# A change to a kernel

A Trainium2 kernel in raw Bass. Each change is traced through the code before it is run; then its result is given, and at the end why.

## The inputs

From the reference program:

~~~python
D_MODEL = 1024
BATCH = 1
SEQ = 256
DEPTH = 2
D_FF = 2816
N_EVEN = (DEPTH + 1) // 2
N_ODD = DEPTH // 2
N_ADA = 9
EPS = 1e-6
NEG_INF = -1e30
Q_BLOCK = 128
CONV_WIDTH = 512
CONV_GROUPS = 8
CONV_TAPS = 3
MLA_HEADS = 8
MLA_NOPE = 64
MLA_ROPE = 32
MLA_V = 64
Q_LORA = 256
KV_LORA = 128
ROPE_THETA = 10000.0
HY_IN = 3 * CONV_WIDTH + Q_LORA + KV_LORA + MLA_ROPE
HY_MIX = CONV_WIDTH + MLA_HEADS * MLA_V
NSA_HEADS = 16
NSA_KV_HEADS = 2
NSA_GROUP = NSA_HEADS // NSA_KV_HEADS
NSA_DK = 64
CMP_BLOCK = 32
CMP_STRIDE = 16
CMP_HID = 128
SLC_BLOCK = 64
N_SEL = 8
WINDOW = 512
FORCE_SCORE = 1e4
NSA_KV_W = 2 * NSA_KV_HEADS * NSA_DK
NSA_IN = NSA_HEADS * NSA_DK + 3 * NSA_KV_W + 3 * NSA_HEADS
N_MIXERS = 2
CONV_WIDTH_2 = 31
N_HEADS = 8
HEAD_DIM = 64
QK_WIDTH = N_HEADS * 2 * HEAD_DIM
V_WIDTH = N_HEADS * 2 * HEAD_DIM
RMS_EPS = 1e-6
SUBLN_EPS = 1e-5
LN_EPS = 1e-5
N_CONV_LAYERS = (DEPTH + 1) // 2
N_ATTN_LAYERS = DEPTH // 2
_drawn_inputs = setup_inputs
def setup_inputs(seed=0):
    out = dict(first_inputs(seed))
    for name, value in second_inputs(seed + 1).items():
        if name != "x":
            out[name + "_2"] = value
    return out
def setup_inputs(seed=0):
    import zlib
    import numpy as np
    out = dict(_drawn_inputs(seed))
    spreads = {}
    factors = {'norm_g': 3.615,
     'hy_q_norm': 8.0,
     'hy_kv_norm': 8.0,
     'nsa_cmp_pe': 21.264,
     'nsa_gate_b': 23.262,
     'attn_lambda_q1_2': 6.694,
     'attn_lambda_q2_2': 3.944,
     'conv_b_pw1_2': 2.667,
     'conv_ln_b_2': 2.809}
    for name, (base, spread) in spreads.items():
        noise = np.random.default_rng([zlib.crc32(name.encode()), seed]).standard_normal(out[name].shape)
        drawn = base * np.exp(spread * noise) if base else spread * noise
        out[name] = __import__('jax').numpy.asarray(drawn.astype(out[name].dtype))
    for name, factor in factors.items():
        out[name] = (out[name] * factor).astype(out[name].dtype)
    return out
~~~

## The kernel

This version passes the check below. Parts that the changes do not touch are left out, as marked.

~~~python
import math
from contextlib import ExitStack
from itertools import groupby
import numpy as np
import concourse.bass as bass
from concourse import mybir
F32 = mybir.dt.float32
F32R = mybir.dt.float32r
BF16 = mybir.dt.bfloat16
I32 = mybir.dt.int32
ALU = mybir.AluOpType
ACT = mybir.ActivationFunctionType
AXX = mybir.AxisListType.X
P = 128
T = 256
TT = T // P
D = 1024
# ... lines 18 to 20 left out
NSTEP = FF // STEP
# ... lines 22 to 36 left out
    at = 0
# ... lines 38 to 49 left out
NCMP = (T - 32) // 16 + 1
# ... lines 51 to 70 left out
def program(nc, x_in, pos_in, vec_in, con_in, ada_in, stream_in, out):
    ctx = ExitStack()
    with ctx:
        def sb(name, shape, dt=F32):
            return ctx.enter_context(nc.sbuf_tensor(name, shape, dt))
        def ps(name, shape):
            return ctx.enter_context(nc.psum_tensor(name, shape, F32))
        def sem(name):
            return ctx.enter_context(nc.semaphore(name))
# ... lines 80 to 85 left out
        hf = sb("hf", [P, KD, T])
# ... lines 87 to 89 left out
        gf = sb("gf", [P, 2 * T])
# ... lines 91 to 96 left out
        var = sb("var", [P, 8])
# ... lines 98 to 113 left out
        small = sb("small", [P, 208])
        hid = sb("hid", [P, 2, 2 * NCMP])
        qT = sb("qT", [P, KD, T])
        kT = sb("kT", [P, KD, T])
        vt = sb("vt", [P, TT, D])
        ot = sb("ot", [P, TT, D])
        pr = sb("pr", [P, 3, 2 * T])
        pT = sb("pT", [P, 2, 2 * T])
        nmax = sb("nmax", [P, 4, 4])
# ... lines 123 to 128 stand in the diff
        N = ps("N", [P, 512])
        x_loaded = sem("x_loaded")
        vec_loaded = sem("vec_loaded")
        con_loaded = sem("con_loaded")
        pos_loaded = sem("pos_loaded")
        raw_in = [sem(f"raw_in{s}") for s in range(3)]
# ... lines 135 to 175 left out
        p_ready = sem("p_ready")
        t_ready = sem("t_ready")
        pt_ready = sem("pt_ready")
        pv_done = sem("pv_done")
        o_read = sem("o_read")
        sqrt_ready = sem("sqrt_ready")
        yg_ready = sem("yg_ready")
# ... lines 183 to 188 stand in the diff
        cmp_hi = sem("cmp_hi")
        cmp_in = sem("cmp_in")
        hid_ready = sem("hid_ready")
        kt_zeroed = sem("kt_zeroed")
        gate_in = sem("gate_in")
        gate_ready = sem("gate_ready")
# ... lines 195 to 215 left out
        for n in range(6):
            layer, j = divmod(n, 3)
# ... lines 218 to 221 left out
        for n in range(6):
            layer, j = divmod(n, 3)
            plan.append(("norm", 6 + n))
            plan.append([("ffn", 4 + 2 * layer + j // 2), ("conformer",) if layer == 0 else ("diff",)][j == 1])
            plan.append(("add", 6 + n))
        plan.append(("end",))
        NSLAB = sum({"ffn": 3 * NSTEP, "hybrid": 14, "nsa": 16, "conformer": 12, "diff": 16}.get(kind, 0)
# ... lines 229 to 242 left out
        def ada_chunks(buf):
# ... lines 244 to 246 left out
            return [t[:, 2 * k:2 * k + 2, :].rearrange("p a b -> p (a b)") for t in
                    (kT[:, :, :], vt[:, :, :].rearrange("p a (b t) -> p (a b) t", t=T)) for k in range(KD // 2)]
        def first_bank(q):
            return [y_bank(2), AB[:, 0, :], AB[:, 1, :], y_bank(3)][q]
        LEAD = {"mla": 1, "nsa": 2, "diff": 1}
        DIFF_SLABS = [4 * part + j for j in range(4) for part in range(3)] + [12, 13, 14, 15]
        def score_bank(g, lead):
            b = g % (lead + 1)
            return Y[:, 2 * b:2 * b + 2, :].rearrange("p k t -> p (k t)") if b < 2 else AB[:, 0, :]
        def turn_bank(G):
            return Y[:, 4 + 2 * (G % 2):6 + 2 * (G % 2), :].rearrange("p k t -> p (k t)")
        def out_bank(bt):
            return M if bt % 2 == 0 else N
        cu = ada_raw[:, 1, 0:4 * (T + 2)].rearrange("p (k t) -> p k t", k=4)
        kz = ada_raw[:, 0, :].rearrange("p (h m t) -> p h m t", h=8, m=2)
        upad = ada_raw[:, 0, 0:KD * (T + 30)].rearrange("p (k t) -> p k t", k=KD)
        cos_, sin_ = ot[:, 1, 512:768], ot[:, 1, 768:1024]
        blocks = [hf[:, 2 * kv:2 * kv + 2, :].rearrange("p k t -> p (k t)")[:, 0:32 * NCMP] for kv in range(2)]
# ... lines 265 to 270 stand in the diff
            gs = []
            for t in range(TT):
                for h in range(0, 8, 2):
                    nk = (t + 1) * P
                    gs.append(dict(
                        units=[(qT[0:96, h + u, t * P:(t + 1) * P], kT[0:96, h + u, 0:nk],
                                [(t * P, ident_b[:, :], causal_b[:, :])]) for u in range(2)],
                        nk=nk, room=T, tiles=t + 1, batch=t, scale=1.0, sums=h,
                        pv=[((h + u) * 64, [vt[:, j, (h + u) * 64:(h + u + 1) * 64] for j in range(t + 1)])
                            for u in range(2)]))
            return gs
        def nsa_groups():
            gs, bt = [], 0
            for t in range(TT):
                for g in range(2):
                    for branch in range(3):
                        if branch == 0:
                            for h in range(0, 8, 4):
# ... lines 289 to 294 left out
                                gs.append(dict(units=us, nk=NCMP, room=P, tiles=1, batch=bt, sums=h,
                                               pv=[((h + u) * 64, [vcz[0:NCMP, g * 64:(g + 1) * 64]])
                                                   for u in range(4)]))
                        else:
                            nk = (t + 1) * P
                            for h in range(0, 8, 2):
# ... lines 301 to 307 left out
                                gs.append(dict(units=us, nk=nk, room=T, tiles=t + 1, batch=bt, sums=h,
                                               pv=[((h + u) * 64, [vt[:, j, at:at + 64] for j in range(t + 1)])
                                                   for u in range(2)]))
                        bt += 1
            return gs
        def diff_groups():
            gs = []
            for pair in range(4):
                for t in range(TT):
                    for h in (2 * pair, 2 * pair + 1):
                        gs.append(dict(
# ... lines 319 to 327 stand in the diff
        DEFERRED = (6, 8, 9, 11)
        def pre_gain(n):
            l, j = divmod(n - 6, 3)
            return v("mix_pre", l * KD, KD) if j == 1 else v("ffn_pre", (2 * l + j // 2) * KD, KD)
        def y_bank(b):
# ... lines 333 to 344 left out
        def _(sp):
# ... lines 346 to 359 left out
            def begin():
                sp.dma_start(vec[:, :], vec_in).then_inc(vec_loaded, 16)
                load_ada(0, 0, None)
                for n, to in enumerate((kT[:, :, :].rearrange("p k t -> p (k t)"),
                                        vt[:, :, :].rearrange("p a b -> p (a b)"))):
                    sp.dma_start(to, ada_in[1, :, n * SLAB:(n + 1) * SLAB]).then_inc(ada_in_[2], 16)
                sp.dma_start(x[:, :, :], x_in).then_inc(x_loaded, 16)
                sp.dma_start(hf[:, :, :].rearrange("p k t -> p (k t)")[:, 0:NCON], con_in).then_inc(con_loaded, 16)
# ... lines 368 to 418 left out
        def _(pe):
# ... lines 420 to 462 left out
            def sums(parts, ones_):
# ... lines 464 to 511 left out
            def by_chunk(banks):
                js = [c.take("slab") for _ in banks]
                for k in range(KD):
                    wait_h(k)
                    for j, bank in zip(js, banks):
                        s_ = j % 3
                        if k == 0:
                            pe.wait_ge(lo_done[s_], j // 3 + 1)
# ... lines 520 to 524 left out
                        if k == KD - 1:
                            mm.then_inc(used[s_], 1)
# ... lines 527 to 536 left out
            def ffn(f):
                q0, n_ada = ADA_FFN.get(f, (0, 0))
                g0 = c.take("g", NSTEP)
# ... lines 540 to 548 left out
                pe.wait_ge(glo_done, g0 + 1)
                down(ring[2][0], first=True)
                def steps(lo_i, hi_i, ada):
                    with pe.Fori(lo_i, hi_i) as i:
# ... lines 553 to 555 left out
                        pe.wait_ge(gf_done, i + g0)
# ... lines 557 to 560 left out
                        pe.wait_ge(glo_done, i + g0)
# ... lines 562 to 569 left out
                pe.wait_ge(glo_done, g0 + NSTEP)
# ... lines 571 to 578 left out
            def result(*readers):
                o = c.take("res")
                old = c.setdefault("hist", [])
                if o >= 2:
                    for s_, n_ in old[o - 2]:
                        pe.wait_ge(s_, n_)
# ... lines 585 to 613 left out
            def turn(n_chunks):
                for m in range(n_chunks // 2):
                    bank = result((h_ready, c["h"] + KD - n_chunks + 2 * m + 2))
                    for cc in range(2):
                        for t in range(TT):
                            at = (2 * m + cc) * P
                            mm = nc.tensor.transpose(bank[:, cc * T + t * P:cc * T + (t + 1) * P],
                                                     ot[:, t, at:at + P], ident[:, :])
                    mm.then_inc(turned, 1)
            keys_read, values_read = {}, {}
            def attention(groups, lead, beside=None):
                g0 = c.take("grp", len(groups))
                b0 = c.take("batch", groups[-1]["batch"] + 1)
                def scores(g):
                    G, gr = g0 + g, groups[g]
                    if "keys" in gr:
                        pe.wait_ge(read_act, keys_read[gr["keys"]])
                    if g > lead:
                        pe.wait_ge(p_ready, G - lead)
                    for u, (q_ap, k_ap, bias) in enumerate(gr["units"]):
                        out_ = score_bank(g, lead)[:, u * gr["room"]:u * gr["room"] + gr["nk"]]
                        nc.tensor.matmul(out_, q_ap, k_ap, start=True, stop=not bias)
                        for i, (b_at, l_ap, r_ap) in enumerate(bias):
                            mm = nc.tensor.matmul(out_[:, b_at:b_at + r_ap.shape[-1]], l_ap, r_ap, start=False,
                                                  stop=(i == len(bias) - 1))
# ... lines 639 to 649 stand in the diff
                                                     ident[:, :])
                            n += 1
                    mm.then_inc(t_ready, 1)
                def values(g):
                    G, gr = g0 + g, groups[g]
                    pe.wait_ge(pt_ready, G + 1)
                    if "values" in gr:
                        pe.wait_ge(read_act, values_read[gr["values"]])
                    bt = b0 + gr["batch"]
                    if bt >= 2:
                        pe.wait_ge(o_read, bt - 1)
                    n = 0
                    for out_at, vs in gr["pv"]:
                        out_ = out_bank(bt)[:, out_at:out_at + vs[0].shape[-1]]
                        for t, v_ap in enumerate(vs):
                            rows_ = v_ap.shape[0]
                            mm = nc.tensor.matmul(out_, pT[0:rows_, G % 2, n * P:(n + 1) * P], v_ap, start=(t == 0),
                                                  stop=(t == len(vs) - 1))
                            n += 1
                    mm.then_inc(pv_done, 1)
                for s_ in range(len(groups) + lead + 1):
                    if s_ < len(groups):
                        scores(s_)
                    if beside and s_ in beside:
                        beside[s_]()
                    if lead <= s_ < len(groups) + lead:
                        transposes(s_ - lead)
                    if s_ > lead:
                        values(s_ - lead - 1)
            def hybrid():
# ... lines 680 to 716 left out
                pe.wait_ge(o_read, c["batch"])
                turn(4)
                out_product()
            def nsa():
# ... lines 721 to 752 left out
                pe.wait_ge(o_read, c["batch"])
# ... lines 754 to 776 left out
            def diff():
# ... lines 778 to 806 left out
                def turn_pair(pair):
                    pe.wait_ge(ot_ready, pair + 1)
# ... lines 809 to 817 left out
                def keys(pair):
# ... lines 819 to 825 left out
                def values(pair):
# ... lines 827 to 830 left out
                beside = {4 * (pair - 1) + i: make(pair) for pair in range(1, 4)
                          for i, make in enumerate((queries, keys, keys_then_values, values))}
                beside.update({12: lambda: turn_pair(0), 13: lambda: turn_pair(1), 16: lambda: turn_pair(2)})
                attention(diff_groups(), LEAD["diff"], beside)
# ... lines 835 to 842 left out
        def _(pool):
            c = Count()
            def tree(sq):
                s0, p0 = c.take("sq", KD), c.take("pair", 3)
                pool.wait_ge(sq_ready, s0 + 2)
                nc.gpsimd.tensor_tensor(sq[:, 0, :], sq[:, 0, :], sq[:, 1, :], ALU.add).then_inc(pair_ready, 1)
                pool.wait_ge(sq_ready, s0 + 4)
                nc.gpsimd.tensor_tensor(sq[:, 2, :], sq[:, 2, :], sq[:, 3, :], ALU.add).then_inc(pair_ready, 1)
                pool.wait_ge(pair_ready, p0 + 2)
                nc.gpsimd.tensor_tensor(sq[:, 0, :], sq[:, 0, :], sq[:, 2, :], ALU.add).then_inc(pair_ready, 1)
# ... lines 853 to 873 left out
        def _(act):
            c = Count()
            def link(ins):
                act_n = c.take("link") + 1
                ins.then_inc(act_link, 1)
                act.wait_ge(act_link, act_n)
            def split(slot, n):
# ... lines 881 to 883 left out
                nc.scalar.activation(hi[slot][:, :], raw[slot][:, :], ACT.Copy).then_inc(hi_done[slot], 1)
# ... lines 885 to 905 left out
            def deviation():
                act.wait_ge(stat_ready, c.take("stat") + 1)
                nc.scalar.activation(root[:, :], M[:, 0:TT * WIDE:WIDE], ACT.Sqrt, bias=eps_[:, 0:1]).then_inc(sqrt_ready, 1)
            def sqrt_table():
                nc.scalar.activation(eps_[:, 1:2], eps_[:, 0:1], ACT.Sqrt)
            def squares():
                for k in range(KD):
                    if c.get("x_new"):
                        act.wait_ge(x_new, c["x_new"] - KD + k + 1)
                    nc.scalar.activation(hf[:, k, :], x[:, k, :], ACT.Square).then_inc(sq_ready, 1)
# ... lines 916 to 919 left out
            def norm(n):
                c.take("hh", KD)
                if n in DEFERRED:
                    g = pre_gain(n)
                    for k in range(KD):
# ... lines 925 to 927 left out
                        nc.scalar.activation(hf[:, k, :], x[:, k, :], ACT.Square).then_inc(sq_ready, 1)
# ... lines 929 to 933 left out
                for k in range(KD):
                    act.wait_ge(u_ready, u0 + k + 1)
                    if n < 6:
                        nc.scalar.activation(h_hi[:, k, :], hf[:, k, :], ACT.Identity,
                                             bias=modv(n // 3, 3 * (n % 3), k)).then_inc(hh_ready, 1)
                    else:
                        nc.scalar.activation(h_hi[:, k, :], hf[:, k, :], ACT.Copy).then_inc(hh_ready, 1)
            def g_split(g, to=g_hi):
                act.wait_ge(gf_done, g + 1)
                nc.scalar.activation(to[:, :], gf[:, :], ACT.Copy).then_inc(ghi_done, 1)
            def ffn(f):
                g0 = c.take("g", NSTEP)
# ... lines 946 to 969 left out
                step(1, y_bank(0), (j0 - 1) % 3, (j0 - 1) // 3 + 1, first=True)
# ... lines 971 to 974 left out
                silu_of(g0 + NSTEP - 1, AB[:, A, :], j % 3, j // 3 + 1)
                next_slab()
                g_split(g0 + NSTEP - 1, z_hi)
# ... lines 978 to 981 left out
            def add(n):
                c.take("x_new", KD)
                if n >= 6:
                    for b in range(KD // 2):
                        result_bank(act, c, n, b)
                        for k in (2 * b, 2 * b + 1):
                            bias = v("b_pw2", k) if n == 7 else 0.0
                            nc.scalar.activation(ysq[:, k, :], Y[:, k, :], ACT.Square, bias=bias).then_inc(sq_ready, 1)
                    deviation()
            def final():
                for k in range(KD):
                    act.wait_ge(x_new, c["x_new"] - KD + k + 1)
                    nc.scalar.activation(hf[:, k, :], x[:, k, :], ACT.Square).then_inc(sq_ready, 1)
# ... lines 995 to 1004 left out
                return [bank[:, 0:T], bank[:, T:2 * T]]
            def bank():
                return AB[:, c.take("res") % 2, :]
            def read(ins):
                c.take("read_a")
# ... lines 1010 to 1033 stand in the diff
                    act.wait_ge(turned, c.take("turned") + 1)
                    for cc in range(2):
                        k = first + 2 * m + cc
                        scale = 1.0 if gain_ is None else gain_
                        nc.scalar.activation(h_hi[:, k, :], halves(bk)[cc], ACT.Copy, scale=scale
                                             ).then_inc(hh_ready, 1)
            def hybrid():
# ... lines 1041 to 1044 left out
                for n, (to, k1) in enumerate(((0, 2), (2, 1))):
                    ready(n)
                    bk = bank()
                    read(nc.scalar.activation(vt[:, n, 0:2 * T], bk, ACT.Copy))
                    act.wait_ge(read_act, c["read_a"])
                    for k in range(k1):
                        nc.scalar.activation(hf[:, to + k, :], vt[:, n, k * T:(k + 1) * T], ACT.Square
# ... lines 1052 to 1055 left out
                for k in range(2):
                    act.wait_ge(lat_u, k + 1)
                    nc.scalar.activation(g_hi[:, k * T:(k + 1) * T], gf[:, k * T:(k + 1) * T], ACT.Copy
                                         ).then_inc(lat_hi, 1)
                act.wait_ge(lat_u, 3)
                nc.scalar.activation(z_hi[:, 0:T], hf[:, 3, :], ACT.Copy).then_inc(lat_hi, 1)
                def copy_u(n, j):
# ... lines 1063 to 1065 left out
                    nc.scalar.activation(silu[:, (n % 2) * T:(n % 2 + 1) * T], bank()[:, 0:T], ACT.Copy
# ... lines 1067 to 1087 left out
                for k in range(4):
                    nc.scalar.activation(h_hi[:, k, :], hf[:, 4 + k, :], ACT.Copy).then_inc(hh_ready, 1)
# ... lines 1090 to 1094 left out
            def nsa():
# ... lines 1096 to 1124 left out
                for kv in range(2):
                    act.wait_ge(blk_ready, kv + 1)
                    nc.scalar.activation((g_hi, z_hi)[kv][:, 0:32 * NCMP], blocks[kv], ACT.Copy).then_inc(cmp_hi, 1)
# ... lines 1128 to 1146 left out
            def conformer():
# ... lines 1148 to 1150 left out
                for j in range(8):
# ... lines 1152 to 1154 left out
                    nc.scalar.activation(silu[:, (j % 2) * T:(j % 2 + 1) * T], bank()[:, T:2 * T], ACT.Sigmoid,
                                         bias=v("b_pw1", 8 + j)).then_inc(u_copied, 1)
                    next_slab()
                for k in range(KD):
                    act.wait_ge(cen_ready, k + 1)
                    nc.scalar.activation(hf[:, k, :], qT[:, k, :], ACT.Square).then_inc(sq_ready, 1)
                operand()
                for k in range(KD + 1):
                    if k < KD:
                        act.wait_ge(ln_u, k + 1)
                        nc.scalar.activation(kT[:, k, :], hf[:, k, :], ACT.Silu, bias=v("ln_b", k)).then_inc(ln_silu, 1)
                    if k:
                        act.wait_ge(ln_silu, k)
                        nc.scalar.activation(h_hi[:, k - 1, :], kT[:, k - 1, :], ACT.Copy).then_inc(hh_ready, 1)
# ... lines 1169 to 1172 left out
            def diff():
# ... lines 1174 to 1176 left out
                def queries(pair):
                    ready(3 * pair)
                    read(nc.scalar.activation(qT[:, 2 * pair:2 * pair + 2, :].rearrange("p k t -> p (k t)"), bank(),
                                              ACT.Copy, scale=0.125))
                    next_slab()
                def keys(pair):
                    ready(3 * pair + 1)
                    b3 = bank().rearrange("p (h t) -> p h t", h=2)
                    h = 2 * pair
                    nc.scalar.activation(kz[0:64, h:h + 2, 0, :], b3[0:64, :, :], ACT.Copy)
                    read(nc.scalar.activation(kz[64:128, h:h + 2, 1, :], b3[64:128, :, :], ACT.Copy))
                    next_slab()
                def values(pair):
                    ready(3 * pair + 2)
                    at = pair * 2 * P
                    read(nc.scalar.activation(vt[:, :, at:at + 2 * P], bank().rearrange("p (a b) -> p a b", a=TT),
                                              ACT.Copy))
                    next_slab()
                def turn_pair(pair):
                    turn(2, gain_=gain[:, 0:1], first=2 * pair)
                act.wait_ge(kt_zeroed, 2)
                queries(0)
                keys(0)
                values(0)
# ... lines 1201 to 1210 stand in the diff
                next_slab()
                ahead()
            steps = {"begin": begin, "norm": norm, "ffn": ffn, "add": add, "final": final, "hybrid": hybrid, "nsa": nsa,
                     "conformer": conformer, "diff": diff}
            for kind, *a in plan:
                if kind in steps:
                    steps[kind](*a)
        @block.vector
        def _(dve):
            c = Count()
            def link(ins):
                n = c.take("link") + 1
                ins.then_inc(dve_link, 1)
                dve.wait_ge(dve_link, n)
# ... lines 1225 to 1228 left out
            def next_slab():
                if c.get("ahead", 0):
# ... lines 1231 to 1234 left out
            def ahead(n=2):
                n = min(n, NSLAB - c.get("slab", 0))
# ... lines 1237 to 1306 left out
            def rsqrt(y, value, t, done=None):
                link(nc.vector.tensor_scalar(y.bitcast(I32), value.bitcast(I32), -0.5, float(0x5f3759df),
                                             ALU.mult, ALU.add))
                for step in range(3):
                    link(nc.vector.tensor_tensor(t, value, y, ALU.mult))
                    link(nc.vector.scalar_tensor_tensor(t, t, -0.5, y, ALU.mult, ALU.mult))
                    last = nc.vector.scalar_tensor_tensor(y, t, 1.5, y, ALU.add, ALU.mult)
                    if step == 2 and done is not None:
                        last.then_inc(done, 1)
                    else:
                        link(last)
# ... lines 1318 to 1371 left out
            def norm(n):
# ... lines 1373 to 1391 left out
                for k in range(KD + 1):
# ... lines 1393 to 1395 left out
                    if k:
                        j = k - 1
                        dve.wait_ge(hh_ready, hh0 + k)
                        if n < 6:
                            ins = nc.vector.scalar_tensor_tensor(
                                h_lo[:, j, :], hf[:, j, :], modv(n // 3, 3 * (n % 3), j),
                                h_hi[:, j, :].bitcast(F32), ALU.add, ALU.subtract)
                        else:
                            ins = nc.vector.tensor_tensor(h_lo[:, j, :], hf[:, j, :], h_hi[:, j, :].bitcast(F32),
                                                          ALU.subtract)
                        ins.then_inc(h_ready, 1)
            def gate_mul(g, b_bank):
# ... lines 1408 to 1410 left out
                nc.vector.tensor_tensor(gf[:, :], silu[:, :], b_bank, ALU.mult).then_inc(gf_done, 1)
            def gate_scaled(g, a_bank, b_bank, slot_b, n_b):
# ... lines 1413 to 1421 left out
                nc.vector.tensor_tensor(gf[:, :], gf[:, :], silu[:, :], ALU.mult).then_inc(gf_done, 1)
# ... lines 1423 to 1426 left out
            def ffn(f):
                q0, n_ada = ADA_FFN.get(f, (0, 0))
                a0 = c.take("ada0", n_ada)
                g0 = c.take("g", NSTEP)
# ... lines 1431 to 1476 left out
            def add(n):
# ... lines 1478 to 1498 left out
                for k in range(KD):
                    if k % 2 == 0:
                        dve.wait_ge(sq_ready, SQ_DONE["add", n] - KD + k + 2)
                    nc.vector.tensor_scalar(hf[:, k, :], Y[:, k, :], gate[:, k:k + 1],
# ... lines 1503 to 1506 left out
                for k in range(KD + 2):
                    if k < KD:
                        dve.wait_ge(yg_ready, yg0 + k + 1)
                        nc.vector.tensor_tensor(hf[:, k, :], hf[:, k, :], N[:, 0:T], ALU.mult).then_inc(dve_link, 1)
                        c.take("link")
                    if 1 <= k <= KD:
                        dve.wait_ge(dve_link, c["link"] - (1 if k < KD else 0))
                        nc.vector.tensor_tensor(x[:, k - 1, :], x[:, k - 1, :], hf[:, k - 1, :], ALU.add
# ... lines 1515 to 1532 left out
            def passing(n=1):
                dve.wait_ge(res_ready, c.take("passing", n) + n)
            def bank():
                return AB[:, c.take("res") % 2, :]
            def halves(bank_):
                return [bank_[:, 0:T], bank_[:, T:2 * T]]
# ... lines 1539 to 1544 stand in the diff
                b0 = c.take("batch", groups[-1]["batch"] + 1)
                for s_ in range(n + lead + 2):
                    if s_ < n:
                        G, gr = g0 + s_, groups[s_]
                        nu = len(gr["units"])
                        dve.wait_ge(s_ready, G + 1)
# ... lines 1551 to 1556 stand in the diff
                        G, gr = g0 + s_ - lead, groups[s_ - lead]
# ... lines 1558 to 1570 stand in the diff
                    bk = bank()
                    dve.wait_ge(hh_ready, c["hh"] - KD + first + 2 * m + 2)
                    for cc in range(2):
                        k = first + 2 * m + cc
                        if gain_ is None:
                            ins = nc.vector.tensor_tensor(h_lo[:, k, :], halves(bk)[cc], h_hi[:, k, :].bitcast(F32),
                                                          ALU.subtract)
                        else:
                            ins = nc.vector.scalar_tensor_tensor(h_lo[:, k, :], halves(bk)[cc], gain_,
                                                                 h_hi[:, k, :].bitcast(F32), ALU.mult, ALU.subtract)
                        ins.then_inc(h_ready, 1)
            def hybrid():
# ... lines 1583 to 1591 left out
                for k in range(2):
                    nc.vector.scalar_tensor_tensor(gf[:, k * T:(k + 1) * T], vt[:, 0, k * T:(k + 1) * T],
                                                   v("q_norm", k), rstd[:, :], ALU.mult, ALU.mult).then_inc(lat_u, 1)
                dve.wait_ge(lat_hi, 2)
                nc.vector.tensor_tensor(g_lo[:, :], gf[:, :], g_hi[:, :].bitcast(F32), ALU.subtract
                                        ).then_inc(lat_ready, 1)
                rstd_of(EPS)
                nc.vector.scalar_tensor_tensor(hf[:, 3, :], vt[:, 1, 0:T], v("kv_norm"), rstd[:, :], ALU.mult,
                                               ALU.mult).then_inc(lat_u, 1)
                dve.wait_ge(rope_ready, 1)
                kr = vt[:, 1, T:2 * T]
                nc.vector.tensor_tensor(gf[64:96, 0:T], kr[96:128, :], sin_[96:128, :], ALU.mult)
                link(nc.vector.tensor_tensor(hf[64:96, 1, :], kr[64:96, :], cos_[64:96, :], ALU.mult))
                link(nc.vector.tensor_tensor(hf[64:96, 1, :], hf[64:96, 1, :], gf[64:96, 0:T], ALU.add))
                nc.vector.tensor_copy(kT[64:96, :, :], hf[64:96, 1, :].unsqueeze(1).to_broadcast([32, 8, T]))
                dve.wait_ge(lat_hi, 3)
                nc.vector.tensor_tensor(z_lo[:, 0:T], hf[:, 3, :], z_hi[:, 0:T].bitcast(F32), ALU.subtract
# ... lines 1609 to 1640 left out
                for t in range(TT):
                    passing() if t == 0 else ready(6)
                    nc.vector.tensor_copy(vt[:, t, 0:512], bank()).then_inc(read_dve, 1)
                    c.take("read_d")
                next_slab()
                def batch(t, bt):
                    reciprocals(bt, 8)
                    nc.vector.tensor_tensor(ot[:, t, 0:512].rearrange("p (h n) -> p h n", h=8),
                                            out_bank(bt)[:, :].rearrange("p (h n) -> p h n", h=8),
                                            rec[:, 0:8].unsqueeze(2).to_broadcast([P, 8, 64]), ALU.mult
                                            ).then_inc(o_read, 1)
# ... lines 1652 to 1670 left out
            def nsa():
# ... lines 1672 to 1678 left out
                for kv in range(2):
# ... lines 1680 to 1683 left out
                    for half in range(2):
                        at = kv * 32 + half * 16
                        pe_ = vec[:, VEC["pe"][0] + at:VEC["pe"][0] + at + 16:2].unsqueeze(2).to_broadcast([P, 8, NCMP])
                        for g in range(2):
                            ins = nc.vector.tensor_tensor(to[:, g, 8 * half:8 * half + 8, :],
                                                          src[:, g, :, half:half + NCMP, 0], pe_, ALU.add)
                    ins.then_inc(blk_ready, 1)
# ... lines 1691 to 1713 left out
                def batch(b_, bt):
                    t, rest = divmod(b_, 6)
                    g, branch = divmod(rest, 3)
                    reciprocals(bt, 8)
                    gs = gates[:, t, :].rearrange("p (h b) -> p h b", b=3)[:, 8 * g:8 * g + 8, branch]
                    if branch == 0:
                        link(nc.vector.scalar_tensor_tensor(rec[:, 0:8], rec[:, 0:8], small[:, t:t + 1], gs,
                                                            ALU.mult, ALU.mult))
                    else:
                        link(nc.vector.tensor_tensor(rec[:, 0:8], rec[:, 0:8], gs, ALU.mult))
                    o = ot[:, t, g * 512:(g + 1) * 512]
                    to = o if branch == 0 else gf[:, :]
                    ins = nc.vector.tensor_tensor(to.rearrange("p (h n) -> p h n", h=8),
                                                  out_bank(bt)[:, :].rearrange("p (h n) -> p h n", h=8),
                                                  rec[:, 0:8].unsqueeze(2).to_broadcast([P, 8, 64]), ALU.mult)
                    if branch:
                        link(ins)
                        ins = nc.vector.tensor_tensor(o, o, gf[:, :], ALU.add)
                    ins.then_inc(o_read, 1)
                    dve.wait_ge(o_read, bt + 1)
# ... lines 1734 to 1739 left out
            def conformer():
# ... lines 1741 to 1745 left out
                def taps(j):
                    n = taps_dve[j]
                    for tap in range(n):
                        for k in (j, j + 1):
                            src = upad[:, k, tap:tap + T]
                            at = c.take("link")
                            if tap == 0:
                                ins = nc.vector.tensor_scalar(qT[:, k, :], src, v("w_dw", k), v("b_dw", k), ALU.mult,
                                                              ALU.add)
                            else:
                                dve.wait_ge(dve_link, at - 1)
                                ins = nc.vector.scalar_tensor_tensor(qT[:, k, :], src, v("w_dw", tap * KD + k),
                                                                     qT[:, k, :], ALU.mult, ALU.add)
                            ins.then_inc(dve_link, 1)
# ... lines 1760 to 1773 left out
                mu = gf[:, 0:T]
# ... lines 1775 to 1780 left out
                for k in range(KD):
                    nc.vector.scalar_tensor_tensor(hf[:, k, :], qT[:, k, :], v("ln_g", k), rstd[:, :], ALU.mult,
# ... lines 1783 to 1789 left out
            def diff():
# ... lines 1791 to 1793 left out
                nc.vector.tensor_tensor(small[:, 4:6], v("lam", 0, 2), v("lam", 2, 2), ALU.mult).then_inc(lam_in, 1)
                link(nc.vector.tensor_scalar(gain[:, 0:1], v("subln"), 1.0 - LAMBDA_INIT, None, ALU.mult))
                for _ in range(5):
                    next_slab()
                c.take("res", 13)
                dve.wait_ge(lam_exp, 1)
# ... lines 1800 to 1827 stand in the diff
                c.take("h", KD)
                beside = {s_: next_slab for s_ in (0, 1, 3, 4, 5, 7, 8, 9, 11)}
                beside.update({12: lambda: (next_slab(), turn_pair(0)), 13: lambda: turn_pair(1)})
                attention(diff_groups(), LEAD["diff"], batch, beside)
                turn_pair(2)
                turn_pair(3)
# ... lines 1834 to 1836 left out
            steps = {"begin": begin, "norm": norm, "ffn": ffn, "add": add, "final": final, "hybrid": hybrid, "nsa": nsa,
                     "conformer": conformer, "diff": diff}
# ... lines 1839 to 1950 left out
~~~

## The check

Each version is built for the chip and then run in the instruction-level simulator with its race detector on. The run must end, and the outputs must be finite and agree with the reference within bounds. A version can fail by a data race, a semaphore race, a deadlock, NaN or inf, wrong values, a read of memory that it has not written, or a refusal by the build. The simulator fills memory that was never written with NaN and refuses most reads of bytes that still belong to an earlier tile.

## Change 1, to the kernel above

~~~diff
--- before.py
+++ after.py
@@ -123,6 +123,8 @@
         sums = sb("sums", [P, 3, 8])
         rec = sb("rec", [P, 8])
         gates = sb("gates", [P, TT, 48])
+        head_sq = sb("head_sq", [P, 2, 4])
+        ratio = sb("ratio", [P, 2, 2])
         Y = ps("Y", [P, KD, T])
         AB = ps("AB", [P, 2, 512])
         M = ps("M", [P, 512])
@@ -183,6 +185,7 @@
         acc_ready = sem("acc_ready")
         up_scaled = sem("up_scaled")
         ot_ready = sem("ot_ready")
+        maps_ready = sem("maps_ready")
         turned = sem("turned")
         cmp_copied = sem("cmp_copied")
         blk_ready = sem("blk_ready")
@@ -265,6 +268,7 @@
         kcz = small[:, 8:8 + 4 * NCMP].rearrange("p (m n) -> p m n", m=2)
         vcz = small[:, 72:72 + 2 * 64]
         TAPS = 31
+        diff_sums = sums[:, :, :].rearrange("p a b -> p (a b)")[:, 0:16].rearrange("p (s u) -> p s u", s=4)
         taps_dve = [DVE_TAPS] * (KD - 2) + [15, 15]
         diag = [a.rearrange("p t (n m) -> p (t n) m", m=P) for a in (vt, ot)]
         def mla_groups():
@@ -319,9 +323,8 @@
                             units=[(qT[:, h, t * P:(t + 1) * P], kz[:, h, m, :],
                                     [(0, slope_b[:, h, :], dist_b[:, t, :])]) for m in range(2)],
                             nk=T, room=T, tiles=TT, batch=2 * pair + t, sums=(h % 2) * 2,
-                            keys=pair, values=pair,
-                            pv=[(((h % 2) * 2 + m) * P, [vt[:, j, h * P:(h + 1) * P] for j in range(TT)])
-                                for m in range(2)]))
+                            keys=pair, values=pair, maps=1,
+                            pv=[((h % 2) * P, [vt[:, j, h * P:(h + 1) * P] for j in range(TT)])]))
             return gs
         def step_slots(j):
             return [((j + r) % 3, (j + r) // 3 - 1) for r in range(3)]
@@ -639,11 +642,14 @@
                     mm.then_inc(s_ready, 1)
                 def transposes(g):
                     G, gr = g0 + g, groups[g]
-                    pe.wait_ge(p_ready, G + 1)
+                    if "maps" in gr:
+                        pe.wait_ge(maps_ready, g + 1)
+                    else:
+                        pe.wait_ge(p_ready, G + 1)
                     if G >= 2:
                         pe.wait_ge(pt_ready, G - 1)
                     n = 0
-                    for u in range(len(gr["units"])):
+                    for u in range(gr.get("maps", len(gr["units"]))):
                         for t in range(gr["tiles"]):
                             at = u * gr["room"] + t * P
                             mm = nc.tensor.transpose(turn_bank(G)[:, n * P:(n + 1) * P], pr[:, G % 3, at:at + P],
@@ -1010,24 +1016,36 @@
                 ins.then_inc(read_act, 1)
             def operand():
                 return c.take("hh", KD)
-            def attention(groups, lead, beside=None):
+            def attention(groups, lead, beside=None, evict=None):
                 g0 = c.take("grp", len(groups))
                 b0 = c.take("batch", groups[-1]["batch"] + 1)
                 for s_, gr in enumerate(groups):
                     G, bt = g0 + s_, b0 + gr["batch"]
+                    if evict and s_ >= lead + 2 and groups[s_ - lead - 1]["batch"] != groups[s_ - lead - 2]["batch"]:
+                        act.wait_ge(pv_done, G - lead - 1)
+                        evict(groups[s_ - lead - 2]["batch"], b0)
                     act.wait_ge(m_ready, G + 1)
                     if G >= 3:
                         act.wait_ge(t_ready, G - 2)
-                    if gr["sums"] == 0 and bt >= 3:
-                        act.wait_ge(o_read, bt - 2)
+                    if "maps" in gr:
+                        if gr["batch"] >= 4:
+                            act.wait_ge(ot_ready, gr["batch"] // 2 - 1)
+                        to_sums = diff_sums[:, gr["batch"] % 4, :]
+                    else:
+                        if gr["sums"] == 0 and bt >= 3:
+                            act.wait_ge(o_read, bt - 2)
+                        to_sums = sums[:, bt % 3, :]
                     for u in range(len(gr["units"])):
                         at = u * gr["room"]
                         ins = nc.scalar.activation(
                             pr[:, G % 3, at:at + gr["nk"]], score_bank(s_, lead)[:, at:at + gr["nk"]], ACT.Exp,
-                            bias=nmax[:, G % 4, u:u + 1], accum_out=sums[:, bt % 3, gr["sums"] + u:gr["sums"] + u + 1])
+                            bias=nmax[:, G % 4, u:u + 1], accum_out=to_sums[:, gr["sums"] + u:gr["sums"] + u + 1])
                     ins.then_inc(p_ready, 1)
                     if beside and s_ in beside:
                         beside[s_]()
+                if evict:
+                    act.wait_ge(pv_done, g0 + len(groups))
+                    evict(groups[-1]["batch"], b0)
             def turn(n_chunks, gain_=None, first=0):
                 for m in range(n_chunks // 2):
                     bk = bank()
@@ -1201,10 +1219,21 @@
                 passing()
                 nc.scalar.activation(small[:, 6:8], bank()[:, 0:2], ACT.Exp, scale=float(P)).then_inc(lam_exp, 1)
                 operand()
+                def evict(b_, b0):
+                    pair, t = divmod(b_, 2)
+                    if pair >= 2 and t == 0:
+                        act.wait_ge(ot_ready, pair - 1)
+                    at = pair * 2 * P
+                    o = out_bank(b0 + b_)[:, 0:2 * P]
+                    nc.scalar.activation(ot[:, t, at:at + 2 * P], o, ACT.Copy)
+                    for h in range(2):
+                        ins = nc.scalar.activation(hf[:, 0, h * P:(h + 1) * P], o[:, h * P:(h + 1) * P], ACT.Square,
+                                                   accum_out=head_sq[:, pair % 2, 2 * t + h:2 * t + h + 1])
+                    ins.then_inc(o_read, 1)
                 beside = {4 * (pair - 1) + i: (lambda run=run, pair=pair: run(pair)) for pair in range(1, 4)
                           for i, run in ((0, queries), (2, keys), (3, values))}
                 beside.update({12: lambda: turn_pair(0), 13: lambda: turn_pair(1)})
-                attention(diff_groups(), LEAD["diff"], beside)
+                attention(diff_groups(), LEAD["diff"], beside, evict)
                 turn_pair(2)
                 turn_pair(3)
                 sqrt_table()
@@ -1539,6 +1568,14 @@
             def reciprocals(bt, n):
                 link(nc.vector.tensor_scalar(rec[:, 0:n], sums[:, bt % 3, 0:n], 1e-20, None, ALU.max))
                 link(nc.vector.reciprocal(rec[:, 0:n], rec[:, 0:n]))
+            def combine(G, gr):
+                s_ = diff_sums[:, gr["batch"] % 4, gr["sums"]:gr["sums"] + 2]
+                r = ratio[:, G % 2, :]
+                dve.wait_ge(p_ready, G + 1)
+                link(nc.vector.reciprocal(r[:, 0:1], s_[:, 1:2]))
+                link(nc.vector.tensor_scalar(r[:, 1:2], s_[:, 0:1], r[:, 0:1], small[:, 204:205], ALU.mult, ALU.mult))
+                p1, p2 = pr[:, G % 3, 0:T], pr[:, G % 3, T:2 * T]
+                nc.vector.scalar_tensor_tensor(p1, p2, r[:, 1:2], p1, ALU.mult, ALU.add).then_inc(maps_ready, 1)
             def attention(groups, lead, batch, beside=None):
                 n = len(groups)
                 g0 = c.take("grp", n)
@@ -1551,6 +1588,8 @@
                         sc = score_bank(s_, lead).rearrange("p (u r) -> p u r", r=gr["room"])[:, 0:nu, 0:gr["nk"]]
                         nc.vector.tensor_reduce(nmax[:, G % 4, 0:nu], sc, AXX, ALU.max, negate=True
                                                 ).then_inc(m_ready, 1)
+                    if 1 <= s_ <= n and "maps" in groups[s_ - 1]:
+                        combine(g0 + s_ - 1, groups[s_ - 1])
                     if beside and s_ in beside:
                         beside[s_]()
                     if lead <= s_ < n + lead:
@@ -1558,13 +1597,16 @@
                         dve.wait_ge(t_ready, G + 1)
                         if G >= 2:
                             dve.wait_ge(pv_done, G - 1)
-                        w = len(gr["units"]) * gr["tiles"] * P
+                        w = gr.get("maps", len(gr["units"])) * gr["tiles"] * P
                         nc.vector.tensor_copy(pT[:, G % 2, 0:w], turn_bank(G)[:, 0:w]).then_inc(pt_ready, 1)
                     if s_ >= lead + 2:
                         g = s_ - lead - 2
                         if g == n - 1 or groups[g + 1]["batch"] != groups[g]["batch"]:
-                            dve.wait_ge(pv_done, g0 + g + 1)
                             bt = groups[g]["batch"]
+                            if "maps" in groups[g]:
+                                dve.wait_ge(o_read, b0 + bt + 1)
+                            else:
+                                dve.wait_ge(pv_done, g0 + g + 1)
                             batch(bt, b0 + bt)
             def turn(n_chunks, gain_=None, first=0):
                 for m in range(n_chunks // 2):
@@ -1800,28 +1842,20 @@
                 c.take("passing")
                 link(nc.vector.tensor_scalar(small[:, 204:205], small[:, 7:8], small[:, 6:7], -LAMBDA_INIT,
                                              ALU.subtract, ALU.add))
-                def head_norms(pair):
-                    sq = hf[:, 0:2, :].rearrange("p t (h n) -> p t h n", h=2)
+                def batch(b_, bt):
+                    pair, t = divmod(b_, 2)
+                    if t == 0:
+                        return
+                    first = diff_sums[:, 2 * pair % 4:2 * pair % 4 + 2, 0:4:2]
+                    v4 = var[:, 0:4]
+                    link(nc.vector.scalar_tensor_tensor(v4.rearrange("p (t h) -> p t h", t=TT), first, 1e-5, first,
+                                                        ALU.mult, ALU.mult))
+                    link(nc.vector.scalar_tensor_tensor(v4, head_sq[:, pair % 2, :], 1.0 / P, v4, ALU.mult, ALU.add))
+                    rsqrt(rec[:, 0:4], v4, gf[:, 0:4])
                     o = ot[:, :, pair * 2 * P:(pair + 1) * 2 * P].rearrange("p t (h n) -> p t h n", h=2)
-                    link(nc.vector.tensor_tensor(sq, o, o, ALU.mult))
-                    link(nc.vector.tensor_reduce(rec[:, 0:4].rearrange("p (t h) -> p t h", t=TT), sq, AXX, ALU.add))
-                    link(nc.vector.tensor_scalar(var[:, 0:4], rec[:, 0:4], 1.0 / P, 1e-5, ALU.mult, ALU.add))
-                    rsqrt(rec[:, 0:4], var[:, 0:4], gf[:, 0:4])
                     nc.vector.tensor_tensor(o, o, rec[:, 0:4].rearrange("p (t h) -> p t h", t=TT).unsqueeze(3
                                             ).to_broadcast([P, TT, 2, P]), ALU.mult).then_inc(ot_ready, 1)
-                def batch(b_, bt):
-                    hp, t = divmod(b_, 2)
-                    reciprocals(bt, 4)
-                    link(nc.vector.tensor_scalar(rec[:, 1:4:2], rec[:, 1:4:2], small[:, 204:205], None, ALU.mult))
-                    g4 = gf[:, :].rearrange("p (h n) -> p h n", h=4)
-                    link(nc.vector.tensor_tensor(g4, out_bank(bt)[:, :].rearrange("p (h n) -> p h n", h=4),
-                                                 rec[:, 0:4].unsqueeze(2).to_broadcast([P, 4, P]), ALU.mult))
-                    nc.vector.tensor_tensor(ot[:, t, hp * 2 * P:(hp + 1) * 2 * P].rearrange("p (h n) -> p h n", h=2),
-                                            g4[:, 0:4:2, :], g4[:, 1:4:2, :], ALU.add).then_inc(o_read, 1)
-                    dve.wait_ge(o_read, bt + 1)
-                    if t == 1:
-                        head_norms(hp)
-                        dve.wait_ge(ot_ready, hp + 1)
+                    dve.wait_ge(ot_ready, pair + 1)
                 def turn_pair(pair):
                     turn(2, gain_=gain[:, 0:1], first=2 * pair)
                 c.take("hh", KD)
~~~

### Trace

1. Hunks in order.
- Buffers: `head_sq` [P,2,4] and `ratio` [P,2,2], 48 bytes per partition. New semaphore `maps_ready`.
- `diff_sums`: a view of the first 16 of the 24 words of `sums`, as 4 slots of 4.
- `diff_groups`: `maps=1`, and `pv` has one entry per group at column `(h % 2) * P`.
- PE `transposes`: waits on `maps_ready` and turns one map.
- ACT `attention`: an `evict` callback, sums redirected to `diff_sums`, waits on `ot_ready`.
- ACT `diff`: `evict` copies the output bank M or N to `ot`, squares it into `hf[:, 0]` with accumulation into `head_sq`, and increments `o_read`.
- DVE: `combine`, a narrower pT copy, and a wait on `o_read` in place of `pv_done` before `batch`.
- DVE `diff`: `head_norms` and the old `batch` removed. The new `batch` works per pair, uses `var`, `rec`, `gf`, `ot`, and increments `ot_ready`.

2. Is the algebra right? `small[:, 204:205]` holds small7 - small6 - LAMBDA_INIT, which is -lambda. `combine` forms r = s1·(1/s2)·(-lambda), then p1 + r·p2. The PV product is therefore s1 times the wanted head output. The norm of raw/s1 with 1e-5 inside the root equals raw / sqrt(mean(raw²) + 1e-5·s1²). `batch` computes `first*1e-5*first`, then `head_sq/P + v4`. The stride `0:4:2` picks columns 0 and 2, the m=0 sums of each head. `head_sq` is indexed `2 * t + h`, matching `v4` viewed as (t h). The formula holds.

3. Can `diff_sums` be overwritten too early? Batch 4 writes slot 0 after `ot_ready` >= 1, which is pair 0 (batches 0 and 1) finished. Batch 6 waits for 2, so pair 1 is finished. `2 * pair % 4` evaluates as (2·pair)%4, giving slots 0,1 for pair 2 and 2,3 for pair 3. The guard matches the reuse.

4. `combine` and `pr`. At DVE step s, group s-1 is combined after `dve.wait_ge(p_ready, G + 1)`. The two scalar operations are each linked, so the per-partition scalar is not read stale, a hazard that the Trainium skill's VectorE page says a DRAIN does not remove. PE turns the group after `maps_ready`. ACT overwrites slot G%3 only after `act.wait_ge(t_ready, G - 2)`, which follows the transpose and hence the combine. All operands are fp32 SBUF at full partitions, and both pointer scalars share a dtype. Nothing is open here.

5. PE progress with the new wait. PE step 3: scores(3), transposes(2) waits `maps_ready` 3, values(1). DVE step 3 reduces group 3, then combines group 2, then waits for `t_ready` 3. The combine precedes that wait, so the steady state advances. `maps_ready` counts from 0 and the wait uses local `g + 1`; the only groups with `maps` come from one diff call, so the base agrees.

6. Output banks. Groups 0 and 1 write columns 0:128 and 128:256 of one bank, one complete accumulation after the other. A second start clears only bits, per the Trainium skill's PSUM page, so finished data stays. PE reuses a bank after `pe.wait_ge(o_read, bt - 1)`. ACT reads it after a `pv_done` wait, while PE is in the other bank. The unused columns 256:512 are not read, since evict takes `[:, 0:2 * P]`.

7. `head_sq` and `hf[:, 0]`. Evict of pair 2, t=0 waits `ot_ready` 1, and pair 3 waits 2, so slot pair%2 is free. Successive evicts rewrite `hf[:, 0]` with an exp, a score and a reduce chained by semaphores between them: exp(4) after evict(0) is required by scores(5), which is required by exp(5), before evict(1) at step 6. Ordered.

8. Which evicts run? Groups: 4 pairs × 2 t × 2 h = 16, with batch = g//2, from 0 to 7. LEAD for diff is 1. The ACT loop has s_ = 0..15. Condition: `s_ >= lead + 2` and `groups[s_ - 2]["batch"] != groups[s_ - 3]["batch"]`.
- s_=3: groups 1 and 0, both batch 0: none.
- s_=4: groups 2 and 1, batches 1 and 0: waits `pv_done` g0+2, evict(0).
- s_=6, 8: evict(1), evict(2).
- s_=10, 12: evict(3), evict(4).
- s_=14: groups 12 and 11, batches 6 and 5: evict(5).
- s_=15: groups 13 and 12, both batch 6: none.

The batch 6 to 7 boundary lies between groups 13 and 14 and needs s_=16, which the loop never reaches. After the loop there is a single call, `evict(groups[-1]["batch"], b0)`, which is evict(7).

9. Does anything else evict batch 6? In diff the only printed increment of `o_read` is the one ending `evict`; the old increment in DVE `batch` is deleted. ACT therefore supplies 7 increments for 8 batches. With b0 = 2 (hybrid, t = 0,1) + 12 (nsa) = 14, `o_read` ends at 21.

10. Who needs the eighth? PE values(14) and (15), batch 7, need `o_read` >= b0+6; evicts 0..5 give exactly that, so PE gets through. DVE copies group 15 at step 16, then waits for b0+7 for batch 6. PE finishes values(15), ACT sees all of `pv_done`, and evict(7) brings b0+7. DVE takes batch 6, where t=0 returns at once. At step 17, g=15, it executes `dve.wait_ge(o_read, b0 + bt + 1)` with bt=7, needing b0+8 = 22 against 21. No later increment exists: ACT goes on to turn_pair(2), then turn_pair(3). PE's turn_pair(3) waits `ot_ready` 4, which only DVE's batch 7 would supply. ACT then waits on `turned`. All three engines are stuck.

11. Could a fault precede this? The missing batch also leaves `ot[:, 0, 768:1024]` and its `head_sq` entries without their values, but the DVE multiply that would consume them sits behind the stuck wait. Could the earlier DVE increments of `o_read` mix with ACT's? The nsa batches end with `dve.wait_ge(o_read, bt + 1)`, and PE passes `pe.wait_ge(o_read, c["batch"])` long before diff, so the writers are separated. Space grows by only tens of bytes.

12. Weighing: the reuse guards and the algebra hold. The drain after the ACT loop covers one batch where lead+1 = 2 trailing steps hide two groups plus a boundary, so batch 6 is dropped. On every schedule the `o_read` count falls one short and DVE waits for ever. The forecast is a deadlock in the diff layer's last batch.

Verdict before the run: it deadlocks (chance of passing: 2 in 100).

### Result

The version deadlocked.

~~~text
DeadlockException: Deadlock detected!
simulate(): machine quiescent with 27 timeline(s) still parked — deadlock:
  core 0 I-11232: parked on SemWait { wait: SyncWait { sync_type: semaphore, id: 167, ant_name: Some("turned"), wait_mode: sem_ge_imm, wait_value: Some(10), wait_reg: None }, receive_overhead_ns: 8 }
  core 0 I-14466: parked on SemWait { wait: SyncWait { sync_type: semaphore, id: 160, ant_name: Some("o_read"), wait_mode: sem_ge_imm, wait_value: Some(22), wait_reg: None }, receive_overhead_ns: 7 }
[cut]
~~~

## Trying a fix

Steps 8 to 10 found it: `o_read` parked at 22 is DVE's last batch, one short without evict(6); `turned` parked at 10 is ACT in turn_pair(3). The repair must evict boundaries in the trailing steps and order evict(7) after evict(6), which share `hf[:, 0]`.

~~~diff
--- before.py
+++ after.py
@@ -1045,4 +1045,9 @@
                         beside[s_]()
                 if evict:
+                    for s_ in range(len(groups), len(groups) + lead + 1):
+                        if groups[s_ - lead - 1]["batch"] != groups[s_ - lead - 2]["batch"]:
+                            act.wait_ge(pv_done, g0 + s_ - lead - 1)
+                            evict(groups[s_ - lead - 2]["batch"], b0)
+                    act.wait_ge(o_read, b0 + groups[-1]["batch"])
                     act.wait_ge(pv_done, g0 + len(groups))
                     evict(groups[-1]["batch"], b0)
~~~

At trailing step 16 groups 14 and 13 differ, so evict(6) runs after `pv_done` g0+14; step 17 adds none. `o_read` reaches 21, which ACT awaits, then evict(7) makes 22. PE needs only b0+6 for batch 7, so no cycle arises. The added wait orders the two writes of `hf[:, 0]`. A race or a wrong value in the first-time finished diff layer could still show, but steps 2 to 7 hold. Chance of passing: 85 in 100.

The patched version passed the check.

The pass confirms that all eight batches are now evicted and no later fault shows; the patched version was not run on a chip. It cures the fault. The added `o_read` wait, which was not tested alone, also holds the copy of evict(7), which touches nothing that evict(6) writes; only the squares share `hf[:, 0]`. "steps 2 to 7 hold" is too wide: one link of step 7 is false. Giving `turned` 10 to turn_pair(3) guesses at left-out lines.

## Why change 1 failed

The rule is counting from the code: a wait needs increments that add up to its value, and here each increment is one. Before the change DVE's own `batch` incremented `o_read`, inside `for s_ in range(n + lead + 2)`, which tests every group's end; ACT's loop stops at the last group. Back-to-back evicts also share `hf[:, 0]`, which no semaphore would order without the added wait. A chip would hang too, since no instruction supplies the 22nd increment.

The trace in hindsight. Step 8 decided it, and steps 9 and 10 carried it to 22 against 21. The message confirms the wait for 22; the 21 is counted from the code. Step 7 is false in "required by scores(5)": scores(5) waits `p_ready` g0+4, which is exp(3). The true chain is exp(4), combine(4), transposes(4), then values(3) behind it on PE, whose `pv_done` evict(1) awaits. Step 10 says "At step 17, g=15"; g = s_ - 3, so it is step 18. PE's calls of `turn_pair` for the last pair stand in left-out lines. The patched version's pass showed no fault in the guards of steps 3 and 4.

To carry over. When per-batch work moves into another engine's software-pipelined loop, list every batch the loop and its drain serve and match the increments to the last wait. When a drain runs two such calls back to back, check what orders their shared scratch.
